# Projection schedule of phase_as: index projections and x groups in one loop, the early gate pass taken out, and a new job order for token groups 2 and 3

A Trainium2 kernel in Tile, reviewed for correctness before it was run.

## The reference

~~~python
import jax, jax.numpy as jnp
from jax import lax
import numpy as np
D_MODEL = 1024
BATCH = 1
SEQ = 2048
DEPTH = 1
HEAD_DIM = 64
RWKV_HEADS = 8
RWKV_WIDTH = RWKV_HEADS * HEAD_DIM
DECAY_LORA = 32
AAA_LORA = 32
ATTN_HEADS = 8
ATTN_WIDTH = ATTN_HEADS * HEAD_DIM
MIX_WIDTH = RWKV_WIDTH + ATTN_WIDTH
Q_RANK = 256
KV_RANK = 128
IDX_HEADS = 4
IDX_DIM = 64
TOPK_MAX = 256
Q_BLOCK = 128
NORM_EPS = 1e-6
LN_EPS = 1e-5
GN_EPS = 64e-5
SHIFT_SIZES = [RWKV_WIDTH, RWKV_WIDTH, RWKV_WIDTH, DECAY_LORA, AAA_LORA]
SHIFT_COLS = sum(SHIFT_SIZES)
IN_SIZES = [SHIFT_COLS, RWKV_WIDTH, Q_RANK, KV_RANK, IDX_DIM, IDX_HEADS, ATTN_WIDTH]
IN_COLS = sum(IN_SIZES)
SHIFT_SPLITS = np.cumsum(SHIFT_SIZES)[:-1].tolist()
IN_SPLITS = np.cumsum(IN_SIZES)[:-1].tolist()
kernel_name = "hymba_rwkv7_dsa_hybrid"
def rmsnorm(x, g):
    xf = x.astype(jnp.float32)
    y = xf * lax.rsqrt(jnp.mean(xf * xf, axis=-1, keepdims=True) + NORM_EPS)
    return (y * g.astype(jnp.float32)).astype(x.dtype)
def layernorm(x, g, b):
    xf = x.astype(jnp.float32)
    mu = jnp.mean(xf, axis=-1, keepdims=True)
    var = jnp.mean(jnp.square(xf - mu), axis=-1, keepdims=True)
    y = (xf - mu) * lax.rsqrt(var + LN_EPS)
    return (y * g.astype(jnp.float32) + b.astype(jnp.float32)).astype(x.dtype)
def rwkv7_scan(r, decay, k, v, kk, a):
    B, T, H, D = r.shape
    tm = lambda t: jnp.moveaxis(t, 1, 0)
    def step(S, inp):
        r_t, w_t, k_t, v_t, kk_t, a_t = inp
        sa = jnp.einsum('bhij,bhj->bhi', S, -kk_t)
        S = (S * w_t[:, :, None, :]
             + sa[..., None] * (kk_t * a_t)[:, :, None, :]
             + v_t[..., None] * k_t[:, :, None, :])
        return S, jnp.einsum('bhij,bhj->bhi', S, r_t)
    S0 = jnp.zeros((B, H, D, D), jnp.float32)
    _, y = lax.scan(step, S0, (tm(r), tm(decay), tm(k), tm(v), tm(kk), tm(a)))
    return jnp.moveaxis(y, 0, 1)
def rwkv7_branch(p_shift, gate, mu_shift, w0, w_up, a0, a_up, k_k, k_a, r_k, gn_g, gn_b):
    B, T, _ = p_shift.shape
    f32 = jnp.float32
    prev = jnp.pad(p_shift, ((0, 0), (1, 0), (0, 0)))[:, :-1]
    xs = p_shift + (prev - p_shift) * mu_shift
    r, k, v, wd, ad = jnp.split(xs, SHIFT_SPLITS, axis=-1)
    wlog = -jax.nn.softplus(-(w0 + jnp.tanh(wd) @ w_up)) - 0.5
    decay = jnp.exp(-jnp.exp(wlog.astype(f32)))
    a = jax.nn.sigmoid((a0 + ad @ a_up).astype(f32))
    heads = lambda t: t.astype(f32).reshape(B, T, RWKV_HEADS, HEAD_DIM)
    r, k, v, a, decay = heads(r), heads(k), heads(v), heads(a), heads(decay)
    kk = k * k_k.astype(f32)
    kk = kk / jnp.maximum(jnp.sqrt(jnp.sum(kk * kk, axis=-1, keepdims=True)), 1e-12)
    k = k * (1.0 + (a - 1.0) * k_a.astype(f32))
    y = rwkv7_scan(r, decay, k, v, kk, a)
    mu = jnp.mean(y, axis=-1, keepdims=True)
    var = jnp.mean(jnp.square(y - mu), axis=-1, keepdims=True)
    y = (y - mu) * lax.rsqrt(var + GN_EPS) * gn_g.astype(f32) + gn_b.astype(f32)
    y = y + jnp.sum(r * k * r_k.astype(f32), axis=-1, keepdims=True) * v
    y = y.reshape(B, T, RWKV_WIDTH).astype(gate.dtype)
    return y * jax.nn.silu(gate)
def dsa_branch(q_down, kv_down, k_idx_raw, w_idx, gate, q_norm_g, kv_norm_g,
               w_uq, w_uk, w_uv, w_qidx, kidx_g, kidx_b):
    B, T, _ = q_down.shape
    f32 = jnp.float32
    c_q = rmsnorm(q_down, q_norm_g)
    c_kv = rmsnorm(kv_down, kv_norm_g)
    q = (c_q @ w_uq).reshape(B, T, ATTN_HEADS, HEAD_DIM)
    q_abs = jnp.einsum('bthd,hrd->bthr', q, w_uk) * (HEAD_DIM ** -0.5)
    q_idx = (c_q @ w_qidx).reshape(B, T, IDX_HEADS, IDX_DIM)
    k_idx = layernorm(k_idx_raw, kidx_g, kidx_b).astype(f32)
    w_i = w_idx * (IDX_HEADS ** -0.5)
    topk = min(TOPK_MAX, T // 4)
    nb = T // Q_BLOCK
    blocks = lambda t: jnp.moveaxis(t.reshape(B, nb, Q_BLOCK, *t.shape[2:]), 1, 0)
    key_pos = jnp.arange(T)
    def attend(args):
        qa, qi, wi, t0 = args
        q_pos = t0 + jnp.arange(Q_BLOCK)
        causal = key_pos[None, :] <= q_pos[:, None]
        logits = jnp.einsum('bqhd,bsd->bqhs', qi.astype(f32), k_idx)
        score = jnp.einsum('bqh,bqhs->bqs', wi.astype(f32), jax.nn.relu(logits))
        score = jnp.where(causal[None], score, -jnp.inf)
        _, idx = lax.top_k(score, topk)
        c_sel = jax.vmap(lambda c, i: c[i])(c_kv, idx).astype(f32)
        valid = idx <= q_pos[None, :, None]
        s = jnp.einsum('bqhr,bqkr->bhqk', qa.astype(f32), c_sel)
        s = jnp.where(valid[:, None], s, -jnp.inf)
        p = jax.nn.softmax(s, axis=-1)
        return jnp.einsum('bhqk,bqkr->bqhr', p, c_sel)
    o_lat = lax.map(attend, (blocks(q_abs), blocks(q_idx), blocks(w_i), jnp.arange(nb) * Q_BLOCK))
    o_lat = jnp.moveaxis(o_lat, 0, 1).reshape(B, T, ATTN_HEADS, KV_RANK).astype(gate.dtype)
    o = jnp.einsum('bthr,hrd->bthd', o_lat, w_uv).reshape(B, T, ATTN_WIDTH)
    return o * jax.nn.silu(gate)
def hybrid_layer(x, norm_g, w_in, mu_shift, w0, w_up, a0, a_up, k_k, k_a, r_k, gn_g, gn_b,
                 q_norm_g, kv_norm_g, w_uq, w_uk, w_uv, w_qidx, kidx_g, kidx_b, w_out):
    xn = rmsnorm(x, norm_g)
    p = xn @ w_in
    p_shift, g_rwkv, q_down, kv_down, k_idx_raw, w_idx, g_attn = jnp.split(p, IN_SPLITS, axis=-1)
    y_rwkv = rwkv7_branch(p_shift, g_rwkv, mu_shift, w0, w_up, a0, a_up, k_k, k_a, r_k, gn_g, gn_b)
    y_attn = dsa_branch(q_down, kv_down, k_idx_raw, w_idx, g_attn, q_norm_g, kv_norm_g,
                        w_uq, w_uk, w_uv, w_qidx, kidx_g, kidx_b)
    y = jnp.concatenate([y_rwkv, y_attn], axis=-1) @ w_out
    return x + y
def setup_inputs(seed: int = 0) -> dict:
    key = jax.random.key(seed)
    ks = jax.random.split(key, 24)
    L = DEPTH
    f32 = jnp.float32
    nrm = lambda k, shape, scale: scale * jax.random.normal(k, shape, f32)
    gain = lambda k, shape: 1.0 + 0.05 * jax.random.normal(k, shape, f32)
    hd = (L, RWKV_HEADS, HEAD_DIM)
    return {
        "x": nrm(ks[0], (BATCH, SEQ, D_MODEL), 1.0),
        "norm_g": gain(ks[1], (L, D_MODEL)),
        "w_in": nrm(ks[2], (L, D_MODEL, IN_COLS), D_MODEL ** -0.5),
        "mu_shift": jax.random.uniform(ks[3], (L, SHIFT_COLS), f32),
        "w0": jax.random.uniform(ks[4], (L, RWKV_WIDTH), f32, -2.0, 2.0),
        "w_up": nrm(ks[5], (L, DECAY_LORA, RWKV_WIDTH), 0.5 * DECAY_LORA ** -0.5),
        "a0": nrm(ks[6], (L, RWKV_WIDTH), 0.5),
        "a_up": nrm(ks[7], (L, AAA_LORA, RWKV_WIDTH), 0.5 * AAA_LORA ** -0.5),
        "k_k": 0.85 + 0.05 * jax.random.normal(ks[8], hd, f32),
        "k_a": gain(ks[9], hd),
        "r_k": nrm(ks[10], hd, 0.1),
        "gn_g": gain(ks[11], hd),
        "gn_b": nrm(ks[12], hd, 0.02),
        "q_norm_g": gain(ks[13], (L, Q_RANK)),
        "kv_norm_g": gain(ks[14], (L, KV_RANK)),
        "w_uq": nrm(ks[15], (L, Q_RANK, ATTN_WIDTH), Q_RANK ** -0.5),
        "w_uk": nrm(ks[16], (L, ATTN_HEADS, KV_RANK, HEAD_DIM), KV_RANK ** -0.5),
        "w_uv": nrm(ks[17], (L, ATTN_HEADS, KV_RANK, HEAD_DIM), KV_RANK ** -0.5),
        "w_qidx": nrm(ks[18], (L, Q_RANK, IDX_HEADS * IDX_DIM), Q_RANK ** -0.5),
        "kidx_g": gain(ks[19], (L, IDX_DIM)),
        "kidx_b": nrm(ks[20], (L, IDX_DIM), 0.02),
        "w_out": nrm(ks[21], (L, MIX_WIDTH, D_MODEL), MIX_WIDTH ** -0.5),
        "final_g": gain(ks[22], (D_MODEL,)),
    }
def reference(x, norm_g, w_in, mu_shift, w0, w_up, a0, a_up, k_k, k_a, r_k, gn_g, gn_b,
              q_norm_g, kv_norm_g, w_uq, w_uk, w_uv, w_qidx, kidx_g, kidx_b, w_out, final_g):
    for l in range(DEPTH):
        x = hybrid_layer(x, norm_g[l], w_in[l], mu_shift[l], w0[l], w_up[l], a0[l], a_up[l],
                         k_k[l], k_a[l], r_k[l], gn_g[l], gn_b[l], q_norm_g[l], kv_norm_g[l],
                         w_uq[l], w_uk[l], w_uv[l], w_qidx[l], kidx_g[l], kidx_b[l], w_out[l])
    return rmsnorm(x, final_g)
_drawn_inputs = setup_inputs
def setup_inputs(seed=0):
    import zlib
    import numpy as np
    out = dict(_drawn_inputs(seed))
    spreads = {}
    factors = {'k_k': 200.0,
     'gn_g': 9.408,
     'gn_b': 24.479,
     'q_norm_g': 6.994,
     'kv_norm_g': 8.0,
     'kidx_g': 7.665,
     'kidx_b': 8.0,
     'w_up': 2.828,
     'k_a': 2.845,
     'r_k': 2.78}
    for name, (base, spread) in spreads.items():
        noise = np.random.default_rng([zlib.crc32(name.encode()), seed]).standard_normal(out[name].shape)
        drawn = base * np.exp(spread * noise) if base else spread * noise
        out[name] = __import__('jax').numpy.asarray(drawn.astype(out[name].dtype))
    for name, factor in factors.items():
        out[name] = (out[name] * factor).astype(out[name].dtype)
    return out
~~~

## The kernel before

This version deadlocked:

~~~text
DeadlockException: Deadlock detected!
Tile m1_1259_7260 (needed by I-7261, InstTensorCopy from kernel.py::496) is waiting for a slot of tag 'm1' of pool 'pX' (bufs=1); all of that tag's slots are held by m1_1251_7211.
Tile rs_1244_7167 (needed by I-7168, InstTensorTensor from kernel.py::109) is waiting for a slot of tag 'rs' of pool 'pX' (bufs=2); all of that tag's slots are held by rs_1169_6759, rs_1189_6868.
Tile t2_1248_7199 (needed by I-7201, InstTensorTensor from kernel.py::530) is waiting for a slot of tag 't2' of pool 'pX' (bufs=6); all of that tag's slots are held by t2_1165_6746, t2_1185_6855, t2_1194_6908, t2_1195_6909, t2_1240_7154, t2_1247_7198.
Tile tr_1254_7243 (needed by I-7244, InstMatmult from kernel.py::651) is waiting for a slot of tag 'tr' of pool 'pXp' (bufs=2); all of that tag's slots are held by tr_1246_7194, tr_1249_7204.
Tile pm_1279_7339 (needed by I-7340, InstMatmult from kernel.py::490) is waiting for a slot of tag 'pm' of pool 'pXp' (bufs=3); all of that tag's slots are held by pm_1245_7169, pm_1253_7218, pm_1265_7278.
Tile wh_1338_7681 (needed by I-7683, InstActivation from kernel.py::453) is waiting for a slot of tag 'wh' of pool 'pX' (bufs=3); all of that tag's slots are held by wh_1114_6489, wh_1274_7329, wh_1277_7335.
If the tiles on a line above must be live at the same time, raise bufs= for their tag or give some of them another tag.
  line 1231, in kernel: with _tile.TileContext(nc, schedule_with_timeline_sim=True) as tc:
~~~

Parts that the change does not touch are left out, as marked.

~~~python
from contextlib import ExitStack, contextmanager
import concourse.bass as bass
import concourse.tile as tile
from concourse import mybir
from concourse._compat import with_exitstack
F32 = mybir.dt.float32
F32R = mybir.dt.float32r
BF16 = mybir.dt.bfloat16
I32 = mybir.dt.int32
U16 = mybir.dt.uint16
F16 = mybir.dt.float16
AF = mybir.ActivationFunctionType
OP = mybir.AluOpType
AX = mybir.AxisListType
PSUM = bass.MemoryType.PSUM
T = 2048
D = 1024
NB = 16
NG = 4
KD = 8
HD = 64
NP = 4
TOPK = 256.0
BIG = 2.0 ** 100
STEPS = 12
LOW = -3.0e38
DEC = 0.6065306597126334
C_R, C_K, C_V, C_WD, C_GR, C_QD, C_KV, C_KI, C_WI, C_GA = (
    0, 512, 1024, 1536, 1600, 2112, 2368, 2496, 2560, 2564)
@with_exitstack
def kernel_body(ctx: ExitStack, tc: tile.TileContext, x, norm_g, w_in, mu_shift, w0, w_up, a0, a_up,
# ... lines 32 to 34 left out
    V, S, G, PE = nc.vector, nc.scalar, nc.gpsimd, nc.tensor
# ... lines 36 to 40 left out
    consts = ctx.enter_context(tc.tile_pool(name="consts", bufs=1))
    def const(shape, dt, name):
        return consts.tile(shape, dt, name=name, tag=name)
# ... lines 44 to 117 left out
    def pools(stack, name, side):
        return (stack.enter_context(tc.tile_pool(name=name, bufs=1, side=side, reuse_waits="tile")),
                stack.enter_context(tc.tile_pool(name=name + "p", bufs=1, side=side, space=PSUM, reuse_waits="tile")))
    with ExitStack() as left, ExitStack() as right:
        env = dict(locals())
        with ExitStack() as sl:
            env["ps_"], env["pss"] = pools(sl, "pS", "left")
            with ExitStack() as sr:
                env["pa"], env["ps"] = pools(sr, "pX", "right")
                phase_as(env)
            sr = ExitStack()
            env["pr"], env["psr"] = pools(sr, "pR", "right")
            phase_r(env)
            sr.close()
        env["pa"], env["ps"] = pools(left, "pT", "left")
        with later(2):
            behind = phase_t(env)
        env["pa"], env["ps"] = pools(right, "pW", "right")
        V.tensor_reduce(any_bad, bad, axis=AX.X, op=OP.max)
        rows = env["ps"].tile([128, 512], F32, name="rows", tag="po", bufs=3)
        PE.matmul(rows[0:1, 0:1], any_bad, ones1, start=True, stop=True)
        V.tensor_scalar(flag, rows[0:1, 0:1], 0.5, None, op0=OP.is_gt)
        with later(3):
            phase_w(env, behind)
    redo = nc.values_load(flag, min_val=0, max_val=1)
    with tc.If(redo > 0):
        again(env)
    if dbg:
        for n in dbg:
            v = locals().get(n)
            for i, t in enumerate(v if isinstance(v, list) else [v]):
# ... lines 149 to 152 left out
                o = nc.dram_tensor(f"dbg_{n}_{i}", list(t.shape), t.dtype, kind="ExternalOutput").ap()
# ... lines 154 to 157 left out
def picker(e, tls, KI, wi_a, wi_s, fast, spare=None):
# ... lines 159 to 179 left out
    def queries(j):
# ... lines 181 to 187 left out
        for hp in range(2):
            pq = e.pss.tile([128, 2, 256], F32, name=nm("lg"), tag="lg", bufs=2)
            for h in range(2):
                for k in range(2):
                    wh = wqh[:, k, 2 * hp + h].rearrange("p a b -> p (a b)")
                    wl = wql[:, k, 2 * hp + h].rearrange("p a b -> p (a b)")
                    PE.matmul(pq[:, h], wh, cq[0][:, k], start=k == 0, stop=False)
                    PE.matmul(pq[:, h], wh, cq[1][:, k], start=False, stop=False)
                    PE.matmul(pq[:, h], wl, cq[0][:, k], start=False, stop=k == 1)
            sl = slice(2 * hp, 2 * hp + 2)
            S.activation(qh[:, sl], pq, AF.Copy)
            V.tensor_tensor(ql[:, sl], pq, f32(qh)[:, sl], op=OP.subtract)
        return qh, ql
    def scores(b, qh, ql):
# ... lines 202 to 204 left out
        for c0 in range(0, n, 512):
            w = min(512, n - c0)
            wp = max(w, 256)
            for h in range(4):
                lg = e.pss.tile([128, 512], F32, name=nm("lg"), tag="lg", bufs=2)
                PE.matmul(lg[:, :wp], qh[:, h, q0:q0 + 128], KI[:, c0:c0 + wp], start=True, stop=False)
                PE.matmul(lg[:, :wp], ql[:, h, q0:q0 + 128], KI[:, c0:c0 + wp], start=False, stop=True)
                rl = tls([128, 512], F32, "rl", 2)
                S.activation(rl[:, :w], lg[:, :w], AF.Relu, scale=wi_a[:, b, h:h + 1])
# ... lines 214 to 231 left out
    def quick(b, xs, on_act):
        n = (b + 1) * 128
        TE = G if on_act else V
# ... lines 235 to 301 left out
    def exact(b, xs, on_act):
# ... lines 303 to 359 left out
        V.memset(col(42), 0.0)
        for i, c0 in enumerate(range(0, n, 512)):
            w = min(512, n - c0)
            xc = xs[:, c0:c0 + w]
# ... lines 364 to 374 left out
    def choose(js):
        for j in js:
            qh, ql = queries(j)
            for b in (2 * j, 2 * j + 1):
                xs = scores(b, qh, ql)
                with e.later():
                    (quick if fast else exact)(b, xs, e.on_act(b))
                yield
# ... lines 383 to 387 left out
def again(env):
    e = NS(env)
    with ExitStack() as st:
        e.ps_, e.pss = e.pools(st, "pS", "left")
        def tls(shape, dt, tag, bufs=1):
            return e.ps_.tile(shape, dt, name=e.nm(tag), tag=tag, bufs=bufs)
        KI = tls([128, T], F32R, "KI")
        e.G.dma_start(KI, e.d_ki)
        wi = tls([128, 2, NB, 4], F32, "wi")
        e.dma(wi, e.d_wi)
        setup, choose = picker(e, tls, KI, wi[:, 0], wi[:, 1], False)
        setup()
        for _ in choose(range(7, 0, -1)):
            pass
    with ExitStack() as st:
        env["pa"], env["ps"] = e.pools(st, "pT", "left")
        phase_t(env)
    with ExitStack() as st:
        env["pa"], env["ps"] = e.pools(st, "pW", "right")
        phase_w(env)
def phase_as(env):
# ... lines 409 to 412 left out
    def tl(shape, dt, tag, bufs=1):
        return pa.tile(shape, dt, name=nm(tag), tag=tag, bufs=bufs)
    def pst(shape, tag, bufs=1):
        return ps.tile(shape, F32, name=nm(tag), tag=tag, bufs=bufs)
    def t2(dt=F32):
        return tl([128, 512], dt, "t2", 6)
    def tls(shape, dt, tag, bufs=1):
        return e.ps_.tile(shape, dt, name=nm(tag), tag=tag, bufs=bufs)
    gb = tl([128, D], F32, "gb")
    dma(gb, bass.AP(tensor=e.norm_g.tensor, offset=e.norm_g.offset, ap=[[0, 128], [1, D]]))
    KI = tls([128, T], F32R, "KI")
# ... lines 424 to 434 left out
    def lora_weights():
# ... lines 436 to 441 left out
        V.tensor_tensor(w2s[64:128], raw[64:128], f32(w2s)[64:128], op=OP.subtract)
    def load_w(cols, pad=False, raw=None):
        if raw is None:
            raw = tl([128, KD, 128], F32, "wraw", 1)
# ... lines 446 to 455 left out
    XH, XL = {}, {}
    def x_group(g):
        xh = tl([128, KD, 512], F32R, "xh", 2)
        xl = tl([128, KD, 512], F32R, "xl", 2)
# ... lines 460 to 485 left out
    def proj(w, g):
        wh, wl = w
        pm = pst([128, 512], "pm", 3)
        for k in range(KD):
            PE.matmul(pm, wh[:, k], XH[g][:, k], start=k == 0, stop=False)
            PE.matmul(pm, wh[:, k], XL[g][:, k], start=False, stop=False)
            PE.matmul(pm, wl[:, k], XH[g][:, k], start=False, stop=k == KD - 1)
        return pm
    def shift(pm, blk, mu, om):
# ... lines 495 to 501 left out
    def row_rsqrt(sqs, ncol, scale, eps, floor=None):
        sm = pst([128, 512], "sm", 1)
        rhs = e.ones1 if ncol == 1 else e.ones2
        for tb in range(4):
            for i, sq in enumerate(sqs):
                PE.matmul(sm[:, tb * ncol:(tb + 1) * ncol], sq[:, tb * 128:(tb + 1) * 128], rhs,
                          start=i == 0, stop=i == len(sqs) - 1)
# ... lines 509 to 522 left out
            V.tensor_copy(rx.rearrange("p (a b) -> p a b", b=w), rs[:, :8, None].to_broadcast([128, 8, w]))
        for tb in range(4):
            src = rs[:, tb:tb + 1].to_broadcast([128, 128]) if ncol == 1 else rx[:, tb * 128:tb * 128 + 128]
            PE.transpose(pb[:, tb * 128:(tb + 1) * 128], src, ident)
        return pb
    def split(t, h, l):
        S.activation(h, t, AF.Copy)
        V.tensor_tensor(l, t, f32(h), op=OP.subtract)
    def split_store(t, dst, sl):
        h = t2(F32R)
        l = t2(F32R)
        split(t, h, l)
        dma(dst[0][sl], f32(h))
        dma(dst[1][sl], f32(l))
    uq = {}
    def query_weights():
        raw = tls([128, 2, 512], F32, "eq", 1)
        dma(raw, e.w_uq[0].rearrange("(k p) c -> p k c", p=128))
        for i in range(2):
            uq[i] = tls([128, 2, 512], F32R, "x16", 2)
        S.activation(uq[0], raw, AF.Copy, scale=0.125)
        V.scalar_tensor_tensor(uq[1], raw, 0.125, f32(uq[0]), op0=OP.mult, op1=OP.subtract)
    def index_proj(g, ws):
        t = t2()
        S.activation(t[0:68], proj(ws[0], g)[0:68], AF.Copy)
        qr, sqs = [], []
        for j in range(2):
            pm = proj(ws[1 + j], g)
            qr.append(t2())
            S.activation(qr[j], pm, AF.Copy)
        return t, qr
    def index_group(g, t, qr):
        sqs = []
        for j in range(2):
            sqs.append(t2())
            S.activation(sqs[j], qr[j], AF.Square)
        rsq = row_rsqrt(sqs, 1, 1.0 / 256, 1e-6)
        pt = pst([128, 4, 64], "tr", 2)
        for k in range(4):
            PE.transpose(pt[:, k], t[0:64, k * 128:(k + 1) * 128], ident[0:64, 0:64])
        kn = t2().rearrange("p (a b c) -> p a b c", a=4, b=2)
        st = tl([128, 4, 6], F32, "bst", 2)
        mv = tl([128, 4, 2], F32, "bmv", 2)
        rs = tl([128, 4], F32, "brs", 2)
        for k in range(4):
            V.bn_stats(st[:, k], pt[:, k])
            V.bn_aggr(mv[:, k], st[:, k])
        ve = tl([128, 4], F32, "bve", 2)
        V.tensor_scalar(ve, mv[:, :, 1], 1e-5, None, op0=OP.add)
        rpow(rs, ve)
        for k in range(4):
            V.tensor_scalar(kn[:, k], pt[:, k][:, None, :].to_broadcast([128, 2, 64]),
                            mv[:, k, 0:1], rs[:, k:k + 1], op0=OP.subtract, op1=OP.mult)
        pk = pst([128, 512], "tr", 2)
        for k in range(4):
            PE.transpose(pk[:, k * 128:(k + 1) * 128], kn[:, k].rearrange("p a b -> p (a b)"), ident)
        kf = t2()
        V.tensor_scalar(kf, pk, e.kig, e.kib, op0=OP.mult, op1=OP.add)
        sl = slice(g * 512, g * 512 + 512)
        S.activation(KI[:, sl], kf, AF.Copy)
        V.tensor_tensor(KI[64:128, sl], kf[64:128], f32(KI)[64:128, sl], op=OP.subtract)
        pt = pst([128, 4, 4], "sm", 1)
        for k in range(4):
            PE.transpose(pt[:, k], t[64:68, k * 128:(k + 1) * 128], ident[64:68, 64:68])
        S.activation(wi_a[:, 4 * g:4 * g + 4], pt, AF.Abs, scale=0.5)
        S.activation(wi_s[:, 4 * g:4 * g + 4], pt, AF.Sign)
        pb = row_spread(rsq, 1)
        ch = tls([128, 2, 512], F32R, "qh")
        cl = tls([128, 2, 512], F32R, "ql")
        for j in range(2):
            V.scalar_tensor_tensor(qr[j], qr[j], e.qgc[:, j:j + 1], pb, op0=OP.mult, op1=OP.mult)
            split(qr[j], ch[:, j], cl[:, j])
        dma(e.d_cq[0][:, :, sl], f32(ch))
        dma(e.d_cq[1][:, :, sl], f32(cl))
        for p in range(NP):
            pq = pst([128, 512], "pm", 3)
            cs = slice(p * 128, p * 128 + 128)
            for j in range(2):
                PE.matmul(pq, uq[0][:, j, cs], ch[:, j], start=j == 0, stop=False)
                PE.matmul(pq, uq[0][:, j, cs], cl[:, j], start=False, stop=False)
                m = PE.matmul(pq, uq[1][:, j, cs], ch[:, j], start=False, stop=j == 1)
            split_store(pq, e.d_q, (slice(None), p, sl))
        return m.ins
    def lora(pm, g):
        xs = shift(pm, 12, e.mu_w, e.om_w)
        for r0 in (0, 64):
            S.activation(xs[r0:r0 + 32], xs[r0:r0 + 32], AF.Tanh)
        wh = tl([128, 512], F32R, "lh", 1)
        wl = tl([128, 512], F32R, "ll", 1)
        S.activation(wh, xs, AF.Copy)
        V.tensor_tensor(wl, xs, f32(wh), op=OP.subtract)
        def part(p, which, bias, dst):
            def finish():
                pl = pst([128, 512], "tr", 2)
                sl = slice(p * 128, p * 128 + 128)
                PE.matmul(pl, w2s[:, which, sl], wh, start=True, stop=False)
                PE.matmul(pl, w2s[:, which, sl], wl, start=False, stop=True)
                at = t2()
                S.activation(at, pl, AF.Sigmoid, bias=bias[:, p:p + 1])
                dma(dst[p][:, g * 512:g * 512 + 512], at)
            return finish
        return [part(p, *x) for p in range(NP) for x in ((1, e.a0c, e.d_a), (0, e.w0c, e.d_sw))]
    ukv = {}
    def latent_weights():
        raw = tl([128, KD, 128], F32, "wraw", 1).rearrange("p a b -> p (a b)").rearrange("p (a b) -> p a b", a=2)
        dma(raw[:, 0].rearrange("p (h d) -> p h d", h=8), e.w_uk[0].rearrange("h r d -> r h d"))
        dma(raw[:, 1].rearrange("p (h d) -> p h d", h=8), e.w_uv[0].rearrange("h r d -> r h d"))
        for i, n in enumerate(("wh", "wl")):
            ukv[i] = tl([128, KD, 128], F32R, n, 3).rearrange("p a b -> p (a b)").rearrange("p (a b) -> p a b", a=2)
        split(raw, ukv[0], ukv[1])
    def latent(pm, g):
        t = t2()
        S.activation(t, pm, AF.Copy)
        sq = t2()
        S.activation(sq, t, AF.Square)
        rs = row_rsqrt([sq], 1, 1.0 / 128, 1e-6)
        parts = []
        wh, wl = ukv[0], ukv[1]
        def norm():
            pb = row_spread(rs, 1)
            V.scalar_tensor_tensor(t, t, e.kvgc, pb, op0=OP.mult, op1=OP.mult)
            parts.extend((t2(F32R), t2(F32R)))
            split(t, *parts)
        def keys_of(p):
            def job():
                h, l = parts
                pk = pst([128, 512], "tr", 2)
                ws = slice(p * 128, p * 128 + 128)
                PE.matmul(pk, wh[:, 0, ws], h, start=True, stop=False)
                PE.matmul(pk, wh[:, 0, ws], l, start=False, stop=False)
                PE.matmul(pk, wl[:, 0, ws], h, start=False, stop=True)
                split_store(pk, e.d_kt, (slice(None), p, slice(g * 512, g * 512 + 512)))
            return job
        def values_of(k):
            def job():
                h, l = parts
                pv = pst([128, 512], "tr", 2)
                ts = slice(k * 128, k * 128 + 128)
                PE.matmul(pv, h[:, ts], wh[:, 1], start=True, stop=False)
                PE.matmul(pv, l[:, ts], wh[:, 1], start=False, stop=False)
                PE.matmul(pv, h[:, ts], wl[:, 1], start=False, stop=True)
                v = t2()
                V.tensor_copy(v, pv)
                dma(e.d_vt[:, 4 * g + k], v.rearrange("p (a b) -> p a b", a=NP))
            return job
        return [norm] + [f(i) for i in range(4) for f in (keys_of, values_of)]
    def keys(p):
        def job(pm, g):
            gsl = slice(g * 512, g * 512 + 512)
            ks = shift(pm, 4 + p, e.mu_r[:, 4 + p:5 + p], e.om_r[:, 4 + p:5 + p])
            dma(e.d_k[p][:, gsl], ks)
            sq = t2()
            S.activation(sq, ks, AF.Square, scale=e.kkc[:, p:p + 1])
            rs = row_rsqrt([sq], 2, None, None, floor=1e-24)
            def finish():
                pb = row_spread(rs, 2)
                kk = t2()
                V.scalar_tensor_tensor(kk, ks, e.kkc[:, p:p + 1], pb, op0=OP.mult, op1=OP.mult)
                dma(e.d_kk[p][:, gsl], kk)
            return finish
        return job
    def shifted(p, blk, dst):
        def job(pm, g):
            xs = shift(pm, blk + p, e.mu_r[:, blk + p:blk + p + 1], e.om_r[:, blk + p:blk + p + 1])
            dma(dst[p][:, g * 512:g * 512 + 512], xs)
        return job
    def gate(p, dst):
        def job(pm, g):
            sg = t2()
            S.activation(sg, pm, AF.Silu)
            dma(dst[p][:, g * 512:g * 512 + 512], sg)
        return job
    jobs = dict(kv=([(0, C_KV, 128)], latent), lora=([(0, C_WD, 64), (64, C_WD, 64)], lora))
    for p in range(NP):
        c = p * 128
        jobs.update({f"r{p}": ([(0, C_R + c, 128)], shifted(p, 0, e.d_r)), f"gr{p}": ([(0, C_GR + c, 128)], gate(p, e.d_gr)),
                     f"k{p}": ([(0, C_K + c, 128)], keys(p)), f"v{p}": ([(0, C_V + c, 128)], shifted(p, 8, e.d_v)),
                     f"ga{p}": ([(0, C_GA + c, 128)], gate(p, e.d_ga))})
    def visit(gs, rounds, nxt=()):
        late = []
        for i, names in enumerate(rounds):
            some = [(load_w(jobs[n][0]), jobs[n][1]) for n in names.split()]
            if "kv" in names.split():
                latent_weights()
            for gi, g in enumerate(gs):
                for w, job in some:
                    pm = proj(w, g)
                    for _ in range(2):
                        if late:
                            late.pop(0)()
                    f = job(pm, g)
                    if f:
                        late += f if isinstance(f, list) else [f]
                if i == len(rounds) - 1:
                    while late:
                        late.pop(0)()
                    if nxt:
                        x_again(nxt[gi])
            yield
    def index_weights():
        raws = tls([128, 2, KD, 128], F32, "xm", 1)
        ws = [load_w([(0, C_KI, 64), (64, C_WI, 4)], pad=True)]
        if not hasattr(e, "kig"):
            e.__dict__.update(e.vectors())
            env.update(e.__dict__)
        return ws + [load_w([(0, C_QD + j * 128, 128)], raw=raws[:, j]) for j in range(2)]
    def mix(main, other, skip):
        for i, _ in enumerate(main):
            if i not in skip:
                next(other, None)
    def gates(gs, rounds):
        for names in rounds:
            some = [(load_w(jobs[n][0]), jobs[n][1]) for n in names.split()]
            for g in gs:
                for w, job in some:
                    job(proj(w, g), g)
    order = (2, 3, 0, 1)
    x_group(2)
    ws = index_weights()
    query_weights()
    x_group(3)
    m = None
    for g in order[:2]:
        with tc.issue_after(m) if m else ExitStack():
            t, qr = index_proj(g, ws)
        m = index_group(g, t, qr)
    gates(order[:2], ["gr0 ga0 gr1", "ga1 gr2", "ga2 gr3 ga3"])
    ws = index_weights()
    for g in order[2:]:
        x_group(g)
    for g in order[2:]:
        t, qr = index_proj(g, ws)
        index_group(g, t, qr)
    lora_weights()
    stored = dma(e.d_ki, f32(KI))
    with tc.issue_after(stored.ins):
        dma(e.d_wo, e.w_out[0].rearrange("(m p) d -> p m d", p=128))
    dma(e.d_wi, wi)
    setup_s()
    shares = choose((7, 6, 5, 4, 3, 1, 2))
    for _ in range(2):
        next(shares)
    mix(visit((0, 1), ["r0 gr0 k0", "lora v0 ga0", "kv r1", "gr1 k1", "v1 ga1", "r2 gr2", "k2 v2", "ga2 r3", "gr3 k3",
                       "v3 ga3"], (2, 3)), shares, (3, 6))
    mix(visit((2, 3), ["r0 k0", "lora v0 r1", "kv v1", "k1 r2", "k2 v2", "r3 k3", "v3"]), shares, (2, 4, 6))
    for _ in shares:
        pass
def phase_r(env):
    e = NS(env)
    nc, tc, pa, ps, dma, V, S, G, PE, f32, rpow, nm, ident = (
        e.nc, e.tc, e.pr, e.psr, e.dma, e.V, e.S, e.G, e.PE, e.f32, e.rpow, e.nm, e.ident)
    C = 64
    NC = 4
    W = 2 * C
    NU = 2 * NC
    HALF = (slice(0, 64), slice(64, 128))
    Q = [slice(32 * q, 32 * q + 32) for q in range(4)]
    ORDER = mybir.DependencyInfo(mybir.DependencyClass.NoSync, mybir.DependencyReason.DATA)
    def tl(shape, dt, tag, bufs=1):
        return pa.tile(shape, dt, name=nm(tag), tag=tag, bufs=bufs)
    def pst(shape, tag, bufs=1):
        return ps.tile(shape, F32, name=nm(tag), tag=tag, bufs=bufs)
    restart = tl([128, NC, C], F32, "restart")
    V.memset(restart, 1.0)
    V.memset(restart[:, :, 0:1], 0.0)
    mask = tl([128, 2, 2, C], F32, "mask")
    V.memset(mask, 1.0)
    for i in range(2):
        V.memset(mask[HALF[i], i, 0], -1.0)
        V.memset(mask[64 * i:64 * i + 32, i, 0, 32:64], 1.0)
        for hs in HALF:
            for m, op in ((0, OP.is_gt), (1, OP.is_ge)):
                G.affine_select(mask[hs, i, m], mask[hs, i, m], pattern=[[1, C]], base=0, channel_multiplier=-1,
                                compare_op=op, fill=0.0)
    hsum = tl([128, 2, 64], F32, "hsum")
    V.memset(hsum, 0.0)
    for h in range(2):
        V.memset(hsum[HALF[h], h], 1.0)
    SB = []
    for j in range(2):
        SB.append(tl([128, 2, 2, 2, 64], F32, f"S{j}"))
        G.memset(SB[j], 0.0)
    fl = lambda t: t.rearrange("p a b -> p (a b)")
    def prep(tq, i, eC, scaled_after):
        sl = slice(tq * W, tq * W + W)
        u = NS(dict(ps=(i, 2 + i), sl=sl, i=i))
        ld = tl([128, 5, NC, C], F32, "ld", 2)
        u.vt = tl([128, 2, C + W], F32, "vt", 4)
        dma(ld.rearrange("p q (g o) c -> p q g (o c)", g=2),
            e.d_rw.rearrange("p q (g i) t -> p q g i t", i=2)[:, :, :, i, sl])
        v = e.d_v4.rearrange("p (g i) t -> p g i t", i=2)[:, :, i]
        if tq:
            dma(u.vt, v[:, :, tq * W - C:tq * W + W])
        else:
            dma(u.vt[:, :, C:], v[:, :, sl])
        if not tq:
            G.memset(u.vt[:, :, 0:C], 0.0)
        sw, kk, a, r, k = (ld[:, n] for n in range(5))
        u.r = r
        half = [slice(2 * g, 2 * g + 2) for g in range(2)]
        L = tl([128, NC, C], F32, "L")
        V.tensor_tensor_scan(fl(L), fl(restart), fl(sw), 0.0, OP.mult, OP.add)
        eL = eLs[i]
        S.activation(eL[:, :, 1:], L, AF.Exp, scale=-DEC)
        S.activation(L, L, AF.Exp, scale=DEC)
        u.eC = eC[:, i]
        S.activation(u.eC, eL[:, :, C], AF.Copy)
        u.X = tl([128, NC, 2, C], F32, "X", 6)
        u.BK = tl([128, NC, 2, C], F32, "BK", 4)
        bp, kp = u.BK[:, :, i], u.BK[:, :, 1 - i]
        V.tensor_tensor(bp, kk, a, op=OP.mult)
        ka = tl([128, NC, C], F32, "ka")
        for p, hf in zip(u.ps, half):
            V.tensor_scalar(ka[:, hf], a[:, hf], e.kac[:, p:p + 1], e.oka[:, p:p + 1], op0=OP.mult, op1=OP.add)
        V.tensor_tensor(k, k, ka, op=OP.mult)
        V.tensor_tensor(kp, k, L, op=OP.mult)
        V.tensor_tensor(bp, bp, L, op=OP.mult)
        V.tensor_tensor(u.X[:, :, 0], kk, eL[:, :, 0:C], op=OP.mult)
        V.tensor_tensor(u.X[:, :, 1], r, eL[:, :, 1:], op=OP.mult)
        u.E = tl([128, 2, NC, 2 * C], F32, "E", 6)
        mk = mask[:, i].rearrange("p a b -> p (a b)")[:, None, :].to_broadcast([128, NC, 2 * C])
        pe = [pst([128, NC, 2 * C], "rp", 2) for h in range(2)]
        for c in range(NC):
            for h in range(2):
                PE.matmul(pe[h][:, c], u.BK[HALF[h], c].rearrange("p a b -> p (a b)"),
# ... lines 848 to 856 left out
        bk = u.BK.rearrange("p c a b -> p c (a b)")
        with tc.issue_after(scaled_after):
            G.tensor_tensor(bk, bk, u.eC[:, :, None].to_broadcast([128, NC, 2 * C]), op=OP.mult)
        return u
# ... lines 861 to 876 left out
    def systems(us):
        du = e.dram([2, 2, NU, 32, 32], F32, nm("du"))
        A = tl([128, 32, 32], F32, "A")
        for i, u in enumerate(us):
            for k in range(2):
                ps_ = slice(64 * i + k * 32, 64 * i + k * 32 + 32)
# ... lines 883 to 887 left out
    def inverse(A):
# ... lines 889 to 900 left out
        TT = tl([128, NU, 32], F32, "TT", 2)
        for i in range(2):
            for k in range(2):
                dma(TT[Q[2 * i + k]], dx[i, k].rearrange("u s t -> s u t"))
        return TT, m_.ins
    def chain(us, TT, eC, y, n, o):
        j = (2 * n + o) % 2
        S0, S1 = SB[j], SB[1 - j]
        slots = [(i, g, h) for g in range(2) for h in range(2) for i in range(2)]
        def read(plane, pr):
            first = {}
            for g, i in ((0, 0), (0, 1), (1, 0), (1, 1)):
                m = PE.matmul(pr[HALF[i], g], us[i].X[:, 2 * g + o, plane], fl(S0[:, i, g]),
                              start=i not in first, stop=False, skip_group_check=True)
                if i in first:
                    tc.add_manual_dep(m.ins, first[i].ins.name, ORDER, reason="first of its half")
                else:
                    first[i] = m
            for i, g, h in slots:
                rows = slice(0, 128) if plane else HALF[1 - i]
                m = PE.matmul(pr[HALF[i], g, HALF[h]], us[i].E[rows, h, 2 * g + o, plane * C:plane * C + C],
                              us[i].SV[rows, 2 * g + o, HALF[h]], start=False, stop=True, skip_group_check=True)
                tc.add_manual_dep(m.ins, first[i].ins.name, ORDER, reason="first of its half")
            return pr
        def solve(k):
            for i, g, h in slots:
                r = Q[2 * i + k]
                PE.matmul(pz[r, g, HALF[h]], TT[r, h * NC + 2 * g + o], R[r, g, HALF[h]], start=True, stop=True,
                          skip_group_check=True)
            for i, u in enumerate(us):
                r = Q[2 * i + k]
                S.activation(u.SV[r, o::2], pz[r], AF.Copy, scale=-1.0)
        R = tl([128, 2, 128], F32, "R")
        both = pst([128, 2, 2, 128], "ch", 1)
        pr, pz = read(0, both[:, 0]), both[:, 1]
        S.activation(R, pr, AF.Copy)
        SP = tl([128, 2, 2, 64], F32, "SP")
# ... lines 938 to 942 left out
        for i, g, h in slots:
            c = 2 * g + o
            PE.matmul(pr[Q[2 * i + 1], g, HALF[h]], us[i].E[Q[2 * i], h, c, 32:64], us[i].SV[Q[2 * i], c, HALF[h]],
                      start=False, stop=True, skip_group_check=True)
        for i in range(2):
            S.activation(R[Q[2 * i + 1]], pr[Q[2 * i + 1]], AF.Copy)
        solve(1)
        pS = pst([128, 2, 2, 64], "ch", 1)
        for i, g, h in slots:
            PE.matmul(pS[HALF[h], i, g], us[i].BT[:, 2 * g + o, HALF[h]], us[i].SV[:, 2 * g + o, HALF[h]],
# ... lines 953 to 955 left out
        S.activation(y[:, o::2], read(1, pst([128, 2, 128], "rp", 2)), AF.Copy)
        return m.ins
    def tail_norm(y):
        yv = y.rearrange("t c (h i) -> t (c h) i", h=2)
# ... lines 960 to 969 left out
        V.tensor_tensor(yv, yv, bc(st[:, 2]), op=OP.mult)
        return m.ins
    def tail_out(us, y):
        pt = pst([128, NC, 2, C], "ch", 1)
        for c in range(NC):
            PE.transpose(pt[:, c].rearrange("p a b -> p (a b)"), y[:, c], ident)
        for i, u in enumerate(us):
            yo = tl([128, 2, W], F32, "yo", 2)
            gr = tl([128, 2, W], F32, "gr", 2)
            dma(gr, e.d_gr4.rearrange("p (g i) t -> p g i t", i=2)[:, :, u.i, u.sl])
            for g, p in enumerate(u.ps):
                S.activation(yo[:, g].rearrange("p (a b) -> p a b", a=2), pt[:, 2 * g:2 * g + 2, i], AF.Identity,
                             scale=e.gng[:, p:p + 1], bias=e.gnb[:, p:p + 1])
# ... lines 983 to 989 left out
    N = T // W
    def behind(ins):
        return tc.issue_after(ins) if ins else ExitStack()
    def begin(n):
        return NS(dict(n=n, eC=tl([128, 2, NC], F32, "eC", 4), us=[]))
    batch = {}
    first = G.memset(eLs[0][:, :, 0:1], 1.0).ins
    with e.later():
        for n in range(2):
            batch[n] = b = begin(n)
# ... lines 1000 to 1007 left out
    for n in range(N):
        b = batch.pop(n)
        new = batch[n + 2] = begin(n + 2) if n + 2 < N else None
        nx = batch.get(n + 1)
        with e.later():
            if nx:
                nx.TT, first = inverse(nx.A)
            if b0:
                with behind(first):
                    tail_norm(y0)
            if new:
                with behind(state):
                    new.us.append(prep(n + 2, 0, new.eC, first))
        y = tl([128, NC, 128], F32, "y", 2)
        state = chain(b.us, b.TT, b.eC, y, n, 0)
        with e.later():
            if nx:
                for u in nx.us:
                    prep2(u)
            if new:
                with behind(state):
                    new.us.append(prep(n + 2, 1, new.eC, first))
                new.A = systems(new.us)
        state = chain(b.us, b.TT, b.eC, y, n, 1)
        with e.later():
            if b0:
                tail_out(b0.us, y0)
        y0, b0 = y, b
    with e.later():
        tail_norm(y0)
        tail_out(b0.us, y0)
def phase_t(env):
# ... lines 1040 to 1042 left out
    C = 512
    HALF = (slice(0, 64), slice(64, 128))
    def tl(shape, dt, tag, bufs=1):
        return pa.tile(shape, dt, name=nm(tag), tag=tag, bufs=bufs)
    def pst(shape, tag, bufs=1):
        return ps.tile(shape, F32, name=nm(tag), tag=tag, bufs=bufs)
# ... lines 1049 to 1054 left out
    KT, VT, Q, MK, GA = {}, {}, {}, {}, {}
    def chunk_in(p, c):
        cs = slice(c * C, c * C + C)
        k = tl([128, 2, C], F32R, "kt", 4)
        for i in range(2):
            dma(f32(k)[HALF[i]], e.d_kt[i][:, p, cs].rearrange("(h d) t -> d h t", h=2))
        v = tl([128, 4, 128], F32, "vt", 5)
        dma(v, e.d_vt[:, 4 * c:4 * c + 4, p])
# ... lines 1063 to 1070 left out
    def load(p, b):
# ... lines 1072 to 1077 left out
        ga = GA[p, b] = tl([128, 128], F32, "ga", 5)
        return dma(ga, e.d_ga[p][:, b * 128:b * 128 + 128]).ins
    def scores(p, b, out):
        n = (b + 1) * 128
# ... lines 1082 to 1086 left out
        sums = tl([128, 2], F32, "sums", 3)
        for nt, c0 in enumerate(range(0, n, C)):
            w = min(C, n - c0)
            wp = max(w, 256)
            k = KT[p, nt]
            for h in range(2):
                pS = pst([128, C], "s", 2)
                PE.matmul(pS[:, :wp], qh[:, h, qs], k[:, h, :wp], start=True, stop=False)
                PE.matmul(pS[:, :wp], ql[:, h, qs], k[:, h, :wp], start=False, stop=True)
                V.tensor_tensor_reduce(out=rows[h][:, c0:c0 + w], in0=pS[:, :w], in1=mk[:, c0:c0 + w],
                                       scale=1.0, scalar=LOW, op0=OP.add, op1=OP.max,
# ... lines 1098 to 1100 left out
        for h in range(2):
            V.tensor_reduce(mx[:, h, 4:5], mx[:, h, :nt], axis=AX.X, op=OP.max, negate=True)
            marks[p, b] = S.activation(rows[h][:, :n], rows[h][:, :n], AF.Exp, bias=mx[:, h, 4:5],
                                       accum_out=sums[:, h:h + 1]).ins
        out.extend((rows, sums))
    def attend(p, b, rows, sums):
# ... lines 1107 to 1148 left out
    load(*units[0])
    for i, u in enumerate(units + [None]):
        out = []
        ready, stores = stores, []
        if i + 1 < len(units):
            with tc.issue_after(load(*units[i + 1])):
                for x in ready:
                    dma(*x)
# ... lines 1157 to 1165 left out
    for x in stores:
        dma(*x)
    at = {b: i for i, (p, b) in enumerate(units) if p == NP - 1}
    return {b: marks[units[at[b] + 4]] for b in at if at[b] + 4 < len(units)}
def phase_w(env, behind={}):
# ... lines 1171 to 1173 left out
    def tl(shape, dt, tag, bufs=1):
        return pa.tile(shape, dt, name=nm(tag), tag=tag, bufs=bufs)
    def pst(shape, tag, bufs=1):
        return ps.tile(shape, F32, name=nm(tag), tag=tag, bufs=bufs)
# ... lines 1178 to 1185 left out
    for tb in range(NB):
# ... lines 1187 to 1190 left out
        dma(yr, e.d_y[:, :, ts])
        with tc.issue_after(behind[tb]) if tb in behind else ExitStack():
            S.activation(yh, yr, AF.Copy)
        V.tensor_tensor(yl, yr, f32(yh), op=OP.subtract)
# ... lines 1195 to 1197 left out
        for hf in range(2):
            ds = slice(hf * 512, hf * 512 + 512)
            po = pst([128, 512], "po", 3)
            for m in range(8):
                PE.matmul(po, yh[:, m], wh[:, m, ds], start=m == 0, stop=False)
                PE.matmul(po, yh[:, m], wl[:, m, ds], start=False, stop=False)
            for m in range(8):
                PE.matmul(po, yl[:, m], wh[:, m, ds], start=False, stop=m == 7)
            V.tensor_tensor(xr[:, ds], po, xr[:, ds], op=OP.add)
            S.activation(po, xr[:, ds], AF.Square, accum_out=st[:, hf:hf + 1])
# ... lines 1208 to 1212 left out
_INS = ['x', 'norm_g', 'w_in', 'mu_shift', 'w0', 'w_up', 'a0', 'a_up', 'k_k', 'k_a', 'r_k', 'gn_g', 'gn_b',
        'q_norm_g', 'kv_norm_g', 'w_uq', 'w_uk', 'w_uv', 'w_qidx', 'kidx_g', 'kidx_b', 'w_out', 'final_g']
_OUTS = [((1, 2048, 1024), 'float32')]
def kernel(**inputs):
# ... lines 1217 to 1220 left out
    from concourse.bass_utils import run_bass_kernel_spmd as _run
    nc = _bacc.Bacc("TRN2", target_bir_lowering=False, num_devices=1)
    arrays, args = {}, []
    for name in _INS:
        a = _np.ascontiguousarray(inputs[name])
        arrays[f"in_{name}_dram"] = a
        args.append(nc.dram_tensor(f"in_{name}_dram", a.shape, _mybir.dt.from_np(a.dtype), kind="ExternalInput").ap())
    for i, (shape, dtype) in enumerate(_OUTS):
        dt = _mybir.dt.from_np(_np.dtype(dtype))
        args.append(nc.dram_tensor(f"out_{i}_dram", shape, dt, kind="ExternalOutput").ap())
    with _tile.TileContext(nc, schedule_with_timeline_sim=True) as tc:
        kernel_body(tc, *args)
    r = _run(nc, [arrays], core_ids=[0])
    return r.results[0]["out_0_dram"]
~~~

## The change

The previous version could not be scheduled because deferred work of the second `visit` piled up and its tiles filled the `t2`, `rs`, `tr` and `wh` slots. This version returns to one loop over the four token groups, which runs the index projections and loads the next x group as each earlier one is finished. The rounds for groups 2 and 3 are rearranged so that the latent jobs drain behind plain shifted projections and the key jobs come last.

~~~diff
--- before.py
+++ after.py
@@ -599,11 +599,10 @@
             cs = slice(p * 128, p * 128 + 128)
             for j in range(2):
                 PE.matmul(pq, uq[0][:, j, cs], ch[:, j], start=j == 0, stop=False)
                 PE.matmul(pq, uq[0][:, j, cs], cl[:, j], start=False, stop=False)
-                m = PE.matmul(pq, uq[1][:, j, cs], ch[:, j], start=False, stop=j == 1)
+                PE.matmul(pq, uq[1][:, j, cs], ch[:, j], start=False, stop=j == 1)
             split_store(pq, e.d_q, (slice(None), p, sl))
-        return m.ins
     def lora(pm, g):
         xs = shift(pm, 12, e.mu_w, e.om_w)
         for r0 in (0, 64):
             S.activation(xs[r0:r0 + 32], xs[r0:r0 + 32], AF.Tanh)
@@ -740,20 +739,13 @@
     x_group(2)
     ws = index_weights()
     query_weights()
     x_group(3)
-    m = None
-    for g in order[:2]:
-        with tc.issue_after(m) if m else ExitStack():
-            t, qr = index_proj(g, ws)
-        m = index_group(g, t, qr)
-    gates(order[:2], ["gr0 ga0 gr1", "ga1 gr2", "ga2 gr3 ga3"])
-    ws = index_weights()
-    for g in order[2:]:
-        x_group(g)
-    for g in order[2:]:
+    for i, g in enumerate(order):
         t, qr = index_proj(g, ws)
         index_group(g, t, qr)
+        if i < 2:
+            x_group(order[i + 2])
     lora_weights()
     stored = dma(e.d_ki, f32(KI))
     with tc.issue_after(stored.ins):
         dma(e.d_wo, e.w_out[0].rearrange("(m p) d -> p m d", p=128))
@@ -763,9 +755,9 @@
     for _ in range(2):
         next(shares)
     mix(visit((0, 1), ["r0 gr0 k0", "lora v0 ga0", "kv r1", "gr1 k1", "v1 ga1", "r2 gr2", "k2 v2", "ga2 r3", "gr3 k3",
                        "v3 ga3"], (2, 3)), shares, (3, 6))
-    mix(visit((2, 3), ["r0 k0", "lora v0 r1", "kv v1", "k1 r2", "k2 v2", "r3 k3", "v3"]), shares, (2, 4, 6))
+    mix(visit((2, 3), ["r0 k0", "lora v0 r1", "kv r2", "r3 v1", "v2 v3", "k1 k2", "k3"]), shares, (2, 4, 6))
     for _ in shares:
         pass
 def phase_r(env):
     e = NS(env)
~~~

## The check

The check is the build for the chip, then a run in the instruction-level simulator with its race detector on. The run must end, and the outputs must be finite and agree with the reference within bounds. The ways it can end:

A. it passes
B. a data race: two accesses to the same memory (SBUF, PSUM or DRAM) that nothing orders, a PSUM bank conflict among them
C. a semaphore race: a wait that different increments can meet, or an increment or clear that is not ordered with a wait and can change what the wait sees
D. deadlock or hang: instructions wait on each other for ever, whether the build finds the cycle, the simulator stops, or the run times out
E. NaN or inf turns up in an output or on the way
F. wrong values: finite, but they differ from the reference by more than the check allows
G. a read of memory that was never written or still holds another tile's data, or an access out of bounds
H. the build refuses the kernel: no space, an operand or instruction that the hardware rules do not allow, or a check of the builder such as low-precision accumulation
I. the chip stops the program with an error

## The review, before the run

**Slots in the second visit.** The deadlock report fits a backlog in `late`. `k1` and `k2` were queued behind latent jobs, so the `ks` tiles of both and the `rs` tiles of `k1` stayed live while `split_store` needed two more `t2` slots.

Replay of the new rounds, with two pops per projection:
- "r0 k0" leaves one key finish, which the next projection pops.
- "lora v0 r1" leaves 6 lora parts of group 3.
- "kv r2" consumes those 6 and adds 9 + 9 latent jobs. The last `r2` pops two, leaving 7 + 9. The two pending `rs` tiles fit `bufs=2`.
- "r3 v1" pops 8: the 7 left of group 2 and the `norm` of group 3. Eight remain.
- "v2 v3" pops those 8, so the queue is empty and `ukv` can free its `wh` and `wl`.
- "k1 k2" and "k3" each have at most one finish waiting, and the last round drains.

The `t2` peak is about one latent `t`, two `parts`, two `split_store` tiles and one shifted tile, which is 6 of 6. `wh` needs two job weights plus `ukv`, 3 of 3. The reported cycle is gone.

`lora` has `lh` and `ll` with one slot, and two parts of group 2 are still queued when group 3 writes. Those parts can be scheduled ahead of the write. The old version passed the same round.

**Index loop.** `x_group(order[i + 2])` takes the `xh`/`xl` slot of the group just projected, and two slots suffice. `ws` keeps three `wh` slots through all four groups, and no `load_w` falls in between. `index_proj` holds three `t2` tiles and `index_group` adds at most a few short-lived ones. `m` is no longer returned and no caller uses it. Safe.

**Visit of groups 0 and 1.** Its rounds still name every `r`, `k`, `v`, `gr` and `ga`, plus `lora` and `kv`. It then restores x for groups 2 and 3. Safe.

**Coverage of the DRAM buffers, the least trusted place.** Each job writes only columns `g * 512:g * 512 + 512`. For groups 2 and 3 the new list names r0-3, k0-3, v0-3, lora and kv. It has no `gr` and no `ga`.

The old list lacked them too, because `gates(order[:2], ["gr0 ga0 gr1", "ga1 gr2", "ga2 gr3 ga3"])` had written them for groups 2 and 3. The change deletes that call. `gates` is still defined but nothing shown calls it, and the left-out stretches of `phase_as` all lie before its definition. The first visit runs gates for `(0, 1)` only. So columns 1024 to 2047 of all four `d_gr` and all four `d_ga` have no writer.

Both are read over the full sequence:
- `tail_out` does `dma(gr, e.d_gr4...[:, :, u.i, u.sl])` for 16 tiles of 128 tokens. Tiles 8 to 15 get unwritten bytes.
- `phase_t` does `dma(ga, e.d_ga[p][:, b * 128:b * 128 + 128])`. Blocks 8 to 15 get unwritten bytes.

Unwritten simulator memory is NaN. The gates multiply both branches' outputs, so `d_y` for the upper 1024 tokens has no valid gates. `w_out` and the final norm would carry the fault into half the output rows. No ordering can repair this, because the producer does not exist. The `redo` path reruns only the picker, `phase_t` and `phase_w`, so it would not write the gates either.

**Races, PSUM, numerics.** No engine, PSUM tag, matmul flag or dtype changes. Tile orders the accesses from their recorded dependences. The remaining jobs compute what they did before.

The failure starts as a read of never-written DRAM and should be seen as NaN during the run or in the output. A direct complaint about the read is the main alternative. A remaining scheduling cycle is less likely.

A 3%, B 1%, C 1%, D 9%, E 49%, F 6%, G 29%, H 1%, I 1%.

Forecast: E.

## The result

The version produced NaN or inf.

~~~text
NonfiniteError: d_ga_62 has 16384 nan elements, 100%
~~~

## The repair

A later version passed the same check. Against the failing version:

~~~diff
--- before.py
+++ after.py
@@ -734,23 +734,28 @@
             some = [(load_w(jobs[n][0]), jobs[n][1]) for n in names.split()]
             for g in gs:
                 for w, job in some:
                     job(proj(w, g), g)
     order = (2, 3, 0, 1)
     x_group(2)
     ws = index_weights()
     query_weights()
     x_group(3)
-    for i, g in enumerate(order):
+    for g in order[:2]:
         t, qr = index_proj(g, ws)
         index_group(g, t, qr)
-        if i < 2:
-            x_group(order[i + 2])
+    gates(order[:2], ["gr0 ga0 gr1", "ga1 gr2", "ga2 gr3 ga3"])
+    ws = index_weights()
+    for g in order[2:]:
+        x_group(g)
+    for g in order[2:]:
+        t, qr = index_proj(g, ws)
+        index_group(g, t, qr)
     lora_weights()
     stored = dma(e.d_ki, f32(KI))
     with tc.issue_after(stored.ins):
         dma(e.d_wo, e.w_out[0].rearrange("(m p) d -> p m d", p=128))
     dma(e.d_wi, wi)
     setup_s()
     shares = choose((7, 6, 5, 4, 3, 1, 2))
     for _ in range(2):
         next(shares)
~~~

## Why

**The fault.** The failing version deletes this call and puts nothing in its place:

`gates(order[:2], ["gr0 ga0 gr1", "ga1 gr2", "ga2 gr3 ga3"])`

With `order = (2, 3, 0, 1)`, that call ran eight gate jobs on token groups 2 and 3. Each job ends in `dma(dst[p][:, g * 512:g * 512 + 512], sg)`, so together they wrote columns 1024 to 2047 of `d_gr[p]` and `d_ga[p]` for every p.

The other gate jobs are in the first `visit`, which runs over `(0, 1)` and fills columns 0 to 1023. The second `visit`, over `(2, 3)`, names only `r`, `k`, `v`, `lora` and `kv`, both before and after the change. The upper half of both gate buffers is therefore left with no writer.

**How the message comes about.** `phase_t` loads the attention gate with `dma(ga, e.d_ga[p][:, b * 128:b * 128 + 128])`. For b from 8 to 15 the whole slice lies in the unwritten half. A slice has 128 × 128 = 16384 elements, exactly the count in `d_ga_62 has 16384 nan elements, 100%`. The simulator fills unwritten memory with NaN, so every element is NaN. The unwritten half of one `d_ga[p]` would be 128 × 1024 = 131072 elements. The count thus points to one block load, not to a scan of the buffer.

The load of `d_gr4` in `tail_out` has the same gap for tiles 8 to 15. It moves 128 × 2 × 128 = 32768 elements, so it is not the access reported.

**The repair.** The restored `gates(order[:2], ...)` line removes the fault: it supplies the missing writes, so this is a cure and does not merely silence the check.

The lines around it make room for it:
- `gates` reads `XH[2]` and `XH[3]`, and `xh` has two slots. The repair therefore puts the `x_group` calls for groups 0 and 1 behind it, which is why the single loop is split in two.
- `gates` calls `load_w` eight times, and tag `wh` has three slots, all held by `ws`. If the first `ws` still served groups 0 and 1, the weights for `gates` would wait on readers that come later in code. The second `ws = index_weights()` lets the first set go.

The repair leaves the new rounds of the second `visit` alone, and it does not bring back `m` or the `issue_after(m)` wrapper. Neither had anything to do with the NaN. The failing version reached the simulator, so the earlier deadlock was already gone. The repaired version passes with the gate pass back, so removing that pass was not needed to end the deadlock.

**What is not settled.** The runs do not show whether the new rounds or the dropped `issue_after(m)` ended the deadlock. Which p and b the reported load belongs to, and why it came before a `d_gr4` load, depends on lines left out and on the schedule. Putting the `gr` and `ga` jobs into the second `visit` would also restore the writes (not run).

## On a chip

By the code, yes: the upper 1024 tokens of both branches would be multiplied by whatever those DRAM bytes held, and half of the output rows would be wrong unless those bytes happened to hold the right gates already. Nothing shown says what unwritten HBM contains on a chip, so whether it would appear as NaN or as finite wrong values is open.

## The review in hindsight

The review was right in cause and letter. The deciding step was the coverage check: it listed the jobs named for groups 2 and 3, saw "It has no `gr` and no `ga`", and asked why the old list could lack them as well. That led to the deleted `gates` call as the only other writer, and to the two loads that read all 2048 columns. It named `dma(ga, e.d_ga[p][:, b * 128:b * 128 + 128])`, whose 128 × 128 slice is the count in the message.

Its slot replay, which ends with an empty queue after "v2 v3", agrees with a version that got past scheduling. One thing could have been sharper. It left 29% for a direct complaint about the read, although it had itself stated that unwritten simulator memory is NaN. Slice sizes would not have decided that share; they help to tell a `d_ga` load from a `d_gr4` load in a later message.

## What to carry to other kernels

When a change removes or moves a pass to ease slot pressure, list for each DRAM buffer which column ranges every remaining job writes, and set that against the ranges its readers take. A job list that looks complete may have relied on another call for part of its range. When a NaN count is reported, compare it with the element count of each reader's slice: here 128 × 128 singled out one kind of load.
When restoring such a pass, place it before its inputs' slots are reused, and reload any weights whose slots it needs.
